# A change to a kernel

A Trainium2 kernel in raw Bass. Each change is traced through the code before it is run; then its result is given, and at the end why.

## The inputs

From the reference program:

~~~python
D_MODEL = 1024
BATCH = 1
SEQ = 256
DEPTH = 2
MIX_WIDTH = D_MODEL
N_MIX_GROUPS = 4
GROUP_WIDTH = MIX_WIDTH // N_MIX_GROUPS
HEAD_DIM = 64
N_HEADS_G = GROUP_WIDTH // HEAD_DIM
NORM_EPS = 1e-6
NEG_INF = -1e30
ROPE_THETA = 500000.0
ROPE_DIMS = HEAD_DIM // 4
RET_THETA = 10000.0
RET_CHUNK = 128
MOBA_BLOCK = 256
MOBA_TOPK = 3
SSM_D_INNER = GROUP_WIDTH
SSM_HEADDIM = 64
SSM_HEADS = SSM_D_INNER // SSM_HEADDIM
SSM_NGROUPS = 2
SSM_D_STATE = 128
SSM_CONV = 4
SSM_CHUNK = 256
SSM_CONV_CH = SSM_D_INNER + 2 * SSM_NGROUPS * SSM_D_STATE
NSA_CMP_BLOCK = 32
NSA_CMP_STRIDE = 16
NSA_CMP_HIDDEN = 256
NSA_SLC_BLOCK = 64
NSA_SLC_TOPK = 16
NSA_WINDOW = 512
NSA_FORCE_BONUS = 1e6
PEER_HEADS = 8
PEER_NKEYS = 128
PEER_EXPERTS = PEER_NKEYS * PEER_NKEYS
PEER_KEY_DIM = 128
PEER_TOPK = 16
PEER_TOKEN_BLOCK = 128
Q_BLOCK = 128
SEQ_MULTIPLE = 256
IN_COLS = sum(w for _, w in IN_SPLITS)
kernel_name = 'hybrid_ret_moba_ssd_nsa_peer'
_drawn_inputs = setup_inputs
def setup_inputs(seed: int = 0) -> dict:
    key = jax.random.key(seed)
    k = jax.random.split(key, 23)
    f32 = jnp.float32
    L = DEPTH
    def normal(kk, shape, scale):
        return scale * jax.random.normal(kk, shape, f32)
    def gain(kk, shape):
        return 1.0 + 0.05 * jax.random.normal(kk, shape, f32)
    flat_cmp = NSA_CMP_BLOCK * HEAD_DIM
    dt0 = jnp.exp(jax.random.uniform(k[7], (L, SSM_HEADS), f32, math.log(1e-3), math.log(1e-1)))
    return {
        'x': normal(k[0], (BATCH, SEQ, D_MODEL), 1.0),
        'norm_mix': gain(k[1], (L, D_MODEL)),
        'w_in': normal(k[2], (L, D_MODEL, IN_COLS), D_MODEL ** -0.5),
        'ret_norm': gain(k[3], (L, GROUP_WIDTH)),
        'ssm_conv_w': normal(k[4], (L, SSM_CONV, SSM_CONV_CH), SSM_CONV ** -0.5),
        'ssm_conv_b': normal(k[5], (L, SSM_CONV_CH), 0.02),
        'ssm_dt_bias': dt0 + jnp.log(-jnp.expm1(-dt0)),
        'ssm_a_log': jnp.log(jax.random.uniform(k[8], (L, SSM_HEADS), f32, 1.0, 16.0)),
        'ssm_d': gain(k[9], (L, SSM_HEADS)),
        'ssm_norm': gain(k[10], (L, SSM_D_INNER)),
        'nsa_pe_k': normal(k[11], (L, NSA_CMP_BLOCK, HEAD_DIM), 0.1),
        'nsa_w1_k': normal(k[12], (L, flat_cmp, NSA_CMP_HIDDEN), flat_cmp ** -0.5),
        'nsa_w2_k': normal(k[13], (L, NSA_CMP_HIDDEN, HEAD_DIM), NSA_CMP_HIDDEN ** -0.5),
        'nsa_pe_v': normal(k[14], (L, NSA_CMP_BLOCK, HEAD_DIM), 0.1),
        'nsa_w1_v': normal(k[15], (L, flat_cmp, NSA_CMP_HIDDEN), flat_cmp ** -0.5),
        'nsa_w2_v': normal(k[16], (L, NSA_CMP_HIDDEN, HEAD_DIM), NSA_CMP_HIDDEN ** -0.5),
        'w_out': normal(k[17], (L, MIX_WIDTH, D_MODEL), MIX_WIDTH ** -0.5),
        'norm_ffn': gain(k[18], (L, D_MODEL)),
        'peer_wq': normal(k[19], (L, D_MODEL, PEER_HEADS * 2 * PEER_KEY_DIM), D_MODEL ** -0.5),
        'peer_keys': normal(k[20], (L, PEER_HEADS, 2, PEER_NKEYS, PEER_KEY_DIM), PEER_KEY_DIM ** -0.5),
        'peer_u': normal(k[21], (L, PEER_EXPERTS, D_MODEL), D_MODEL ** -0.5),
        'peer_v': normal(k[22], (L, PEER_EXPERTS, D_MODEL), PEER_HEADS ** -0.5),
        'norm_final': gain(k[6], (D_MODEL,)),
    }
def setup_inputs(seed=0):
    import zlib
    import numpy as np
    out = dict(_drawn_inputs(seed))
    spreads = {}
    factors = {'nsa_pe_k': 4.192}
    for name, (base, spread) in spreads.items():
        noise = np.random.default_rng([zlib.crc32(name.encode()), seed]).standard_normal(out[name].shape)
        drawn = base * np.exp(spread * noise) if base else spread * noise
        out[name] = jnp.asarray(drawn.astype(out[name].dtype))
    for name, factor in factors.items():
        out[name] = (out[name] * factor).astype(out[name].dtype)
    return out
~~~

## The kernel

This version passes the check below. Parts that the changes do not touch are left out, as marked.

~~~python
from contextlib import ExitStack
import numpy as np
import concourse.bass as bass
from concourse import mybir
F32 = mybir.dt.float32
F32R = mybir.dt.float32r
F16 = mybir.dt.float16
U32 = mybir.dt.uint32
ALU = mybir.AluOpType
ACT = mybir.ActivationFunctionType
AX = mybir.AxisListType
P = 128
DEPTH, SEQ, D = 2, 256, 1024
TT = SEQ // P
DC = D // P
HD, NH = 64, 4
GW = HD * NH
NEG = -1e30
EPS = 1e-6
CONV = 4
CMP_LEN, CMP_STRIDE = 32, 16
NCMP = (SEQ - CMP_LEN) // CMP_STRIDE + 1
CPAD = 32
CHUNKS = CMP_LEN * HD // P
ROPE16 = 16
HEADS, KEYS, TOPK = 8, 128, 16
EXPERTS = KEYS * KEYS
SLOTS = 4
PIECE = 1024
N_XBC, N_PROJ, N_OUT, N_WQ = 3, 18, 4, 8
OUT0 = N_PROJ
WQ0 = OUT0 + N_OUT
PROJ = [0, 1, 2, 3, 4, 5, 6, 11, 12, 13, 14, 15, 16, 17]
SPLIT = PROJ + [OUT0 + k for k in range(N_OUT)] + [WQ0 + k for k in range(N_WQ)]
KEY0 = 2 * (WQ0 + N_WQ)
# ... lines 36 to 42 stand in the diff
W_SCALE = 2.0 ** 15
TILES = EXPERTS // P
V0 = U0 + TILES
PIECES = V0 + TILES
Y_BLOCK = {3: 1, 4: 0, 5: 2, 6: 3, 11: 4, 12: 5, 13: 6, 14: 7, 15: 8, 16: 9, 17: 10}
W1 = 7
GATED = 16
def slot_of(u, k):
    if 11 <= u <= 14:
        return 2 * W1 + 4 * (u - 11) + 2 * k
    return 2 * u + k
def slot_of_w1(m):
    return 2 * W1 + 2 * m + 1
M_PAIRS = ((6, None), (2, None), (0, "ret_norm"), (4, "ssm_norm"))
OUT_BANK = (0, 1, 4, 5)
QT_BANK = (0, 1, 4, 5)
WIDE_BANK = (6, 7, 4, 5)
H_BANK = ((4, 5, 6, 7), (2, 3, 6, 7))
GATE, DT, K_WIN, V_WIN, K_CMP, V_CMP, K_SLC, V_SLC = 0, 12, 128, 192, 256, 320, 384, 448
NSA_Q, MOBA_Q, MOBA_K, MOBA_V, RET_Q, RET_K, RET_V, RET_G, SSM_Z = (256 * i for i in range(2, 11))
YW = 11 * 256
CONSTS = {}
_at = 0
for _name, _width in (("ident", 128), ("tri", 384), ("negk", 384), ("negq", 384), ("gamma", 16),
                      ("cr", 128), ("sr", 128), ("c16", 32), ("s16", 32), ("cmpneg", 64), ("any", 2),
                      ("blkd", 4), ("sum4", 15), ("iota", 129)):
    CONSTS[_name] = (_at, _at + _width)
    _at += _width
NCONST = _at
PARAMS = {}
_at = 0
for _name, _width in (("norm_mix", 8), ("norm_ffn", 8), ("conv_w", 24), ("conv_b", 6), ("ret_norm", 2),
# ... lines 75 to 79 left out
def shape_constants():
    c = np.zeros((P, NCONST), np.float32)
    def put(name, a):
        lo, hi = CONSTS[name]
        c[:, lo:hi] = np.asarray(a, np.float32).reshape(P, hi - lo)
    p = np.arange(P)[:, None]
    t = np.arange(SEQ)
# ... lines 87 to 99 left out
        both = [np.concatenate([co, co], 1), np.concatenate([-si, si], 1)]
# ... lines 101 to 121 left out
def first_direct(q):
    return min(GROUPS, 2 * q + 4)
def direct_tiles(g):
    return HK + 2 * sum(first_direct(q) <= g for q in range(HK // 2))
class Signals:
    def __init__(self, sem):
        self.s_par = sem("s_par")
        self.landed = [sem(f"landed{i}") for i in range(SLOTS)]
        self.piece_done = sem("piece_done")
# ... lines 131 to 133 left out
        self.hi_ready = sem("hi_ready")
        self.hi_used = sem("hi_used")
        self.lo_ready = sem("lo_ready")
# ... lines 137 to 173 left out
        self.folded = sem("folded")
        self.rt_free = sem("rt_free")
        self.gelu_done = sem("gelu_done")
        self.o_ready = sem("o_ready")
        self.w_done = sem("w_done")
        self.w_used = sem("w_used")
        self.w_mul = sem("w_mul")
        self.pair_done = sem("pair_done")
        self.vlo_ready = sem("vlo_ready")
def program(nc, x_t, stream, params, consts, w_last, out_t):
    ctx = ExitStack()
    with ctx:
# ... lines 186 to 223 left out
        X = sb("X", [P, TT, D])
        WF = sb("WF", [P, D])
        ring = sb("ring", [P, SLOTS, PIECE])
        HX = sb("HX", [P, 2, DC, SEQ], F32R)
# ... lines 228 to 230 left out
        G = sb("G", [P, KEYS, SEQ])
# ... lines 232 to 238 left out
        slotT = sb("slotT", [P, 2, SEQ])
# ... lines 240 to 242 left out
        STG = sb("STG", [P, 2, 2, SEQ])
        SQ = sb("SQ", [P, TT, D])
        PS = ctx.enter_context(nc.psum_tensor("PS", [P, 8, 512], F32))
        def cn(name, lo=0, hi=None):
            a, b = CONSTS[name]
            return CN[:, a + lo:(b if hi is None else a + hi)]
        def pr(name, lo=0, hi=None):
            a, b = PARAMS[name]
            return PR[:, a + lo:(b if hi is None else a + hi)]
        ident = cn("ident")
        Gf = G[:, :, :].rearrange("p e t -> p (e t)")
        used = [0]
        def region(width):
            lo = used[0]
            used[0] += width
            assert used[0] <= KEYS * SEQ
            return Gf[:, lo:lo + width]
        Y = region(TT * YW).rearrange("p (t n) -> p t n", t=TT)
        XC = region(6 * SEQ).rearrange("p (b n) -> p b n", b=6)
        XS = region(TT * GW).rearrange("p (t n) -> p t n", t=TT)
        XDT = region(TT * GW).rearrange("p (t n) -> p t n", t=TT)
        T = region(12 * SEQ).rearrange("p (b n) -> p b n", b=12)
# ... lines 265 to 274 left out
        K2 = region(2 * SEQ).rearrange("p (s n) -> p s n", s=2)
# ... lines 276 to 284 left out
        def small(n):
            lo = _s[0]
            _s[0] += n
            assert _s[0] <= 256
            return SM[:, lo:lo + n]
# ... lines 290 to 301 left out
        rbase = 64 * SEQ
        def late(lo, width):
            return Gf[:, rbase + lo:rbase + lo + width]
        QT = late(0, 4096).rearrange("p (b n) -> p b n", b=16)
        S = late(4096, 4096).rearrange("p (t b n) -> p t b n", t=TT, b=16)
# ... lines 307 to 327 left out
        bank = [PS[:, b, :] for b in range(8)]
        def h_part(k, c):
            return bank[H_BANK[k][c // 2]][:, c % 2 * SEQ:(c % 2 + 1) * SEQ]
        with nc.Block() as block:
            @block.sync
            def _(sp):
# ... lines 334 to 337 left out
                for layer in range(DEPTH):
# ... lines 339 to 343 left out
                    for s in range(SLOTS):
                        if layer > 0:
                            sp.wait_ge(last.vlo_ready, TILES - SLOTS + (s - V0) % SLOTS + 1)
# ... lines 347 to 350 left out
                    with sp.Fori(1, U0 // SLOTS + 1) as r:
                        for s in range(SLOTS):
                            sp.wait_ge(L.piece_done, r * SLOTS + (s - SLOTS + 1))
                            sp.dma_start(ring[:, s, :], stream[layer, r * SLOTS + s]).then_inc(L.landed[s], 16)
                    for n in range(SLOTS * (U0 // SLOTS + 1), U0 + SLOTS):
                        sp.wait_ge(L.piece_done, n - SLOTS + 1)
                        sp.dma_start(ring[:, n % SLOTS, :], stream[layer, n]).then_inc(L.landed[n % SLOTS], 16)
                    with sp.Fori(0, TILES // SLOTS) as r:
                        for s in range(SLOTS):
                            sp.wait_ge(L.lo_ready, r * SLOTS + (s + 1))
                            n = U0 + SLOTS + s
                            sp.dma_start(ring[:, n % SLOTS, :], stream[layer, r * SLOTS + n]).then_inc(L.landed[n % SLOTS], 16)
                    with sp.Fori(0, TILES // SLOTS - 1) as r:
                        for s in range(SLOTS):
                            sp.wait_ge(L.vlo_ready, r * SLOTS + (s + 1))
                            n = V0 + SLOTS + s
                            sp.dma_start(ring[:, n % SLOTS, :], stream[layer, r * SLOTS + n]).then_inc(L.landed[n % SLOTS], 16)
                for t in range(TT):
                    sp.wait_ge(f_out, t + 1)
                    sp.dma_start(out_t[:, t, :], X[:, t, :]).then_inc(stored, 16)
                sp.wait_ge(wf_in, 16)
                sp.wait_ge(stored, 16 * TT)
            @block.gpsimd
            def _(pool):
                for layer in range(DEPTH):
                    L = signals[layer]
                    last = signals[layer - 1]
                    nc.gpsimd.memset(BL[:, :, :, NCMP:32], 0.0).then_inc(padded, 1)
                    nc.gpsimd.memset(HV[:, :, :, :, :], 0.0).then_inc(padded, 1)
                    def low(b, slot, done):
                        nc.gpsimd.tensor_tensor(WL[:, b, :], ring[:, slot, :], WH[:, b, :].bitcast(F32),
                                                ALU.subtract).then_inc(done, 1)
                    pieces = [slot_of(u, k) for u in SPLIT for k in range(2)]
                    for q, n in enumerate(pieces):
                        pool.wait_ge(L.mix_hi, q + 1)
                        if q >= 2:
                            pool.wait_ge(L.piece_done, pieces[q - 2] + 1)
                        elif layer > 0:
                            pool.wait_ge(last.piece_done, PIECES - 1 + q)
                        if q == 0:
                            pool.wait_ge(L.diag_ready, TT)
                        if n == 2 * WQ0:
                            pool.wait_ge(L.diag_ready, 2 * TT)
                        low(q % 2, n % SLOTS, L.mix_lo)
                    for k in range(SLOTS):
# ... lines 396 to 406 stand in the diff
                                                ALU.subtract).then_inc(L.gl_ready, 1)
                    with pool.Fori(0, HK // SLOTS) as r:
                        for s in range(SLOTS):
                            low_g(s, r * SLOTS + s, r * SLOTS + (s + 1))
                    pool.wait_ge(L.pair_done, HK // 2)
                    with pool.Fori(HK // SLOTS, TILES // SLOTS) as r:
                        for s in range(SLOTS):
                            low_g(s, r * SLOTS + s, r * SLOTS + (s + 1))
            @block.tensor
            def _(pe):
                for layer in range(DEPTH):
                    L = signals[layer]
                    last = signals[layer - 1]
                    def piece(n):
                        pe.wait_ge(L.landed[n % SLOTS], 16 * (n // SLOTS + 1))
                        return ring[:, n % SLOTS, :]
                    def spin(o, n):
                        for _ in range(n):
                            nc.tensor.matmul(o, ones[:, :], ones[:, :], start=True, stop=True)
                    def h_turn(k):
                        spin(h_part(k, 0)[:, 0:P], 9 if k else 11)
                        pe.wait_ge(L.diag_ready, TT * (k + 1))
                        for c in range(DC):
                            for t in range(TT):
                                o = h_part(k, c)[:, t * P:(t + 1) * P]
                                mm = nc.tensor.matmul(o, X[:, t, c * P:(c + 1) * P], DG[:, t, :], start=True, stop=True)
                            if c % 2 == 1:
                                mm.then_inc(L.h_done, 1)
                    def parts(s):
                        return [W[:, s % 2, :].rearrange("p (c m) -> p c m", c=DC) for W in (WH, WL)]
                    def by_column(u, b, first=0):
                        for k in range(2):
                            q = 2 * SPLIT.index(u) + k
                            o = bank[b][:, k * SEQ:(k + 1) * SEQ]
                            wh, wl = parts(q)
# ... lines 442 to 451 left out
                            mm.then_inc(L.piece_done, 1)
                    def by_token(u, b, k):
# ... lines 454 to 471 left out
                        mm.then_inc(L.piece_done, 1)
                    def project(n, halves=(0, 1)):
                        j = PROJ.index(n)
                        if 0 in halves:
# ... lines 476 to 481 left out
                        else:
                            for k in halves:
# ... lines 484 to 496 left out
                    def scores(a, b, a_first):
# ... lines 498 to 501 left out
                        if a_first:
                            nc.tensor.matmul(o[:, 0:128], a[:, 0:P], b[:, 0:P], start=True, stop=True)
                            mm = nc.tensor.matmul(o[:, 128:384], a[:, P:SEQ], b[:, 0:SEQ], start=True, stop=True)
                        else:
                            nc.tensor.matmul(o[:, 0:256], a[:, 0:P], b[:, 0:SEQ], start=True, stop=True)
                            mm = nc.tensor.matmul(o[:, 256:384], a[:, P:SEQ], b[:, P:SEQ], start=True, stop=True)
# ... lines 508 to 552 left out
                    def compress(m):
# ... lines 554 to 562 left out
                        mm.then_inc(L.piece_done, 1)
# ... lines 564 to 568 left out
                    def acr(pair):
                        for i in range(2):
                            h = 2 * pair + i
                            nc.tensor.matmul(bank[6][:, i * SEQ:(i + 1) * SEQ], DA[:, 0, h, :], tri[:, 0:SEQ],
                                             start=True, stop=False)
                            mm = nc.tensor.matmul(bank[6][:, i * SEQ + P:(i + 1) * SEQ], DA[:, 1, h, :],
                                                  tri[:, SEQ:SEQ + P], start=False, stop=True)
# ... lines 576 to 667 left out
                    def m_turn(k, ready, n):
                        c = M_PAIRS[k][0]
                        pe.wait_ge(ready, n)
# ... lines 671 to 678 left out
                    def out_piece(k, h):
# ... lines 680 to 696 left out
                        if end and h == 1:
# ... lines 698 to 701 left out
                            lowers(1).then_inc(L.piece_done, 1)
                        else:
# ... lines 704 to 707 left out
                            lowers(1).then_inc(L.piece_done, 1)
# ... lines 709 to 732 left out
                    def wide(o, wh, wl, hi, lo, used, first=0):
                        pe.wait_ge(*hi)
                        for c in range(DC):
                            if first:
                                pe.wait_ge(L.hl_ready, first + c)
                            mm = nc.tensor.matmul(o, wh[:, c, :], HX[:, :, c, :], start=(c == 0), stop=False,
                                                  skip_group_check=True)
                        mm.then_inc(used, 1)
                        pe.wait_ge(*lo)
                        for c in range(DC):
                            mm = nc.tensor.matmul(o[:, 0:SEQ], wl[:, c, :], HH[:, c, :], start=False, stop=(c == DC - 1),
                                                  skip_group_check=True)
                        mm.then_inc(L.piece_done, 1)
                    for k in range(2 * N_WQ):
# ... lines 747 to 749 left out
                        wide(bank[QT_BANK[k % 4]], *parts(q), (L.mix_hi, q + 1), (L.mix_lo, q + 1), L.mix_used,
# ... lines 751 to 753 left out
                    for kp in range(N_KEYS):
                        w = piece(KEY0 + kp).rearrange("p (b n) -> p b n", b=8)
                        for t in range(TT):
                            for quad in range(2):
# ... lines 758 to 764 left out
                                mm.then_inc(L.piece_done if t == TT - 1 and quad == 1 else L.key_done, 1)
                                sets_k += 1
                    def experts_in(s, ready):
                        o = bank[4 + s // 2][:, s % 2 * SEQ:(s % 2 + 1) * SEQ]
                        wh, wl = parts(s)
                        pe.wait_ge(L.hi_ready, ready)
                        for c in range(DC):
                            nc.tensor.matmul(o, wh[:, c, :], HH[:, c, :], start=(c == 0), stop=False)
                            mm = nc.tensor.matmul(o, wh[:, c, :], HL[:, c, :], start=False, stop=False)
                        mm.then_inc(L.hi_used, 1)
                        pe.wait_ge(L.lo_ready, ready)
                        for c in range(DC):
                            mm = nc.tensor.matmul(o, wl[:, c, :], HH[:, c, :], start=False, stop=(c == DC - 1))
                        mm.then_inc(L.piece_done, 1)
                    def place(g):
                        for i in range(4):
                            o = bank[6 + g][:, i * P:(i + 1) * P]
                            for a in range(2):
                                mm = nc.tensor.matmul(o, O2[:, 4 * g + i, 0:P], O1[:, 4 * g + i, a * P:(a + 1) * P],
                                                      start=(a == 0), stop=(a == 1))
                        mm.then_inc(L.w_done, 1)
                    for s in range(SLOTS):
                        experts_in(s, s + 1)
                    def rounds_in(lo, hi):
                        with pe.Fori(lo, hi) as r:
                            for s in range(SLOTS):
                                if s % 2 == 0:
                                    pe.wait_ge(L.gelu_done, r * 2 + (s // 2 - 1))
                                experts_in(s, r * SLOTS + (s + 1))
                    def wide_in(s, ready):
                        wide(bank[WIDE_BANK[s]], *parts(s), (L.hi_ready, ready), (L.lo_ready, ready), L.hi_used)
                    def rounds_wide(lo, hi):
                        with pe.Fori(lo, hi) as r:
                            for s in range(SLOTS):
                                pe.wait_ge(L.folded, r * SLOTS + (s - 3 - SLOTS * WIDE_ROUND))
                                wide_in(s, r * SLOTS + (s + 1))
                    rounds_in(1, WIDE_ROUND)
                    for s in range(SLOTS):
                        if s >= 2:
                            pe.wait_ge(L.gelu_done, 2 * WIDE_ROUND - 3 + s)
                        wide_in(s, WIDE_ROUND * SLOTS + s + 1)
                    rounds_wide(WIDE_ROUND + 1, TURN_ROUND)
                    pe.wait_ge(L.key_evac, 8)
                    pe.wait_ge(L.rt_ready, 3 * TT)
                    for k in range(3):
                        for t in range(TT):
                            o = bank[k][:, t * P:(t + 1) * P] if k < 2 else w_whole[:, t, :]
# ... lines 812 to 817 stand in the diff
                        pe.wait_ge(L.o_ready, s + 1)
# ... lines 819 to 833 stand in the diff
                        def product(g, w, t, h, begin, end):
                            return nc.tensor.matmul(bank[2 * t + h], g[:, t * P:(t + 1) * P], w[:, h * 512:h * 512 + 512],
                                                    start=begin, stop=end)
                        def uppers(t):
                            for h in range(2):
                                product(gh, wh, t, h, False, False)
                            product(gl, wh, t, 0, False, False)
                            return product(gl, wh, t, 1, False, False)
                        def lowers(t):
                            product(gh, wl, t, 0, False, last)
                            return product(gh, wl, t, 1, False, last)
                        pe.wait_ge(L.hi_ready, ready + TILES)
                        if first:
                            pe.wait_ge(L.gh_ready, ready)
                            for t in range(TT):
                                for h in range(2):
                                    product(gh, wh, t, h, True, False)
                        pe.wait_ge(L.gl_ready, ready)
                        if first:
                            for t in range(TT):
                                for h in range(2):
                                    mm = product(gl, wh, t, h, False, False)
                            mm.then_inc(L.hi_used, 1)
                            pe.wait_ge(L.vlo_ready, ready)
                            lowers(0)
                            lowers(1).then_inc(L.piece_done, 1)
                        elif last:
                            uppers(0)
                            pe.wait_ge(L.vlo_ready, ready)
                            lowers(0).then_inc(L.half_done, 1)
                            uppers(1).then_inc(L.hi_used, 1)
                            lowers(1).then_inc(L.piece_done, 1)
                        else:
                            uppers(0)
                            uppers(1).then_inc(L.hi_used, 1)
                            pe.wait_ge(L.vlo_ready, ready)
                            lowers(0)
                            lowers(1).then_inc(L.piece_done, 1)
                    pe.wait_ge(L.rt_free, 3)
                    for s in range(SLOTS):
                        experts_out(s, s + 1, first=(s == 0))
                    with pe.Fori(1, TILES // SLOTS - 1) as r:
                        for s in range(SLOTS):
                            experts_out(s, r * SLOTS + (s + 1))
                    for s in range(SLOTS):
                        experts_out(s, TILES - SLOTS + s + 1, last=(s == SLOTS - 1))
                    pe.wait_ge(L.w_used, GROUPS)
            @block.scalar
            def _(act):
# ... lines 883 to 889 left out
                for layer in range(DEPTH):
                    L = signals[layer]
                    last = signals[layer - 1]
                    def rough_root(src, dst, ready, done, n):
                        act.wait_ge(ready, n)
# ... lines 895 to 897 left out
                    def upper(q):
# ... lines 899 to 903 left out
                        elif layer > 0:
                            act.wait_ge(last.hi_used, 2 * TILES - 1 + q)
                            act.wait_ge(last.vlo_ready, TILES - 1 + q)
                        nc.scalar.copy(WH[:, q % 2, :], ring[:, n % SLOTS, :]).then_inc(L.mix_hi, 1)
                    def take(n, next_too=True):
# ... lines 909 to 914 left out
                        act.wait_ge(L.piece_done, slot_of(n, 1) + 1)
# ... lines 916 to 967 left out
                    for s in range(2):
                        nc.scalar.copy(K2[0:HD, s, :], bank[2][0:HD, s * SEQ:(s + 1) * SEQ])
                        cp = nc.scalar.copy(K2[HD:P, s, 0:SEQ - 1], bank[2][HD:P, s * SEQ + 1:(s + 1) * SEQ])
# ... lines 971 to 1005 left out
                    act.wait_ge(L.piece_done, slot_of_w1(7) + 1)
# ... lines 1007 to 1061 left out
                    def high(b, slot):
                        nc.scalar.copy(WH[:, b, :], ring[:, slot, :]).then_inc(L.hi_ready, 1)
                    def gelu(dst, b):
                        nc.scalar.activation(dst, bank[4 + b].rearrange("p (e n) -> p e n", e=2),
                                             ACT.Gelu).then_inc(L.gelu_done, 1)
                    def high_k(k):
                        act.wait_ge(*arrival(U0 + k))
                        if k >= 2:
                            act.wait_ge(L.hi_used, k - 1)
                            act.wait_ge(L.lo_ready, k - 1)
# ... lines 1072 to 1074 left out
                        high(k % 2, (U0 + k) % SLOTS)
                    def high_r(r, s):
                        q, n = arrival(U0 + s)
                        act.wait_ge(q, r * 16 + n)
                        act.wait_ge(L.hi_used, r * SLOTS + (s - 1))
                        act.wait_ge(L.lo_ready, r * SLOTS + (s - 1))
                        high(s % 2, (U0 + s) % SLOTS)
                    def high_v(r, s):
                        q, n = arrival(V0 + s)
                        act.wait_ge(q, r * 16 + n)
                        act.wait_ge(L.hi_used, r * SLOTS + (TILES + s - 1))
                        act.wait_ge(L.vlo_ready, r * SLOTS + (s - 1))
                        high(s % 2, (U0 + s) % SLOTS)
                    for k in range(2):
                        high_k(k)
                    for k in range(8):
                        kp, t, quad = k // 4, k // 2 % 2, k % 2
                        if k % 4 == 3:
                            act.wait_ge(L.piece_done, KEY0 + kp + 1)
                        else:
                            act.wait_ge(L.key_done, 3 * kp + k % 4 + 1)
                        nc.scalar.copy(S[:, t, 8 * kp + 4 * quad:8 * kp + 4 * quad + 4, :],
                                       bank[k % 4].rearrange("p (b n) -> p b n", b=4)).then_inc(L.key_evac, 1)
                    for k in (2, 3):
                        high_k(k)
                    act.wait_ge(L.piece_done, U0 + 2)
                    gelu(G[:, 0:2, :], 0)
                    def rounds_gelu(lo, hi):
                        with act.Fori(lo, hi) as r:
                            for s in range(SLOTS):
                                high_r(r, s)
                                if s == 1:
                                    act.wait_ge(L.piece_done, r * SLOTS + U0)
                                    gelu(G[:, bass.ds(r * SLOTS - 2, 2), :], 1)
                                if s == 3:
                                    act.wait_ge(L.piece_done, r * SLOTS + (U0 + 2))
                                    gelu(G[:, bass.ds(r * SLOTS, 2), :], 0)
# ... lines 1112 to 1118 stand in the diff
                    high_k(w0)
                    high_k(w0 + 1)
                    act.wait_ge(L.piece_done, U0 + w0)
                    gelu(G[:, w0 - 2:w0, :], 1)
                    high_k(w0 + 2)
                    high_k(w0 + 3)
                    act.wait_ge(L.folded, 2)
                    gelu_wide(G[:, w0:w0 + 2, :])
                    with act.Fori(WIDE_ROUND + 1, HK // SLOTS) as r:
                        for s in range(SLOTS):
                            high_r(r, s)
                            if s == 1:
                                act.wait_ge(L.folded, r * SLOTS - w0)
                                gelu_wide(G[:, bass.ds(r * SLOTS - 2, 2), :])
                            if s == 3:
# ... lines 1134 to 1140 stand in the diff
                        if cut < SEQ:
                            nc.scalar.activation(G[:, lo:lo + 2, cut:SEQ], src[:, :, cut:SEQ], ACT.Gelu)
                        if q >= 2:
                            act.wait_ge(L.pair_done, q - 1)
                        nc.scalar.activation(STG[:, q % 2, :, 0:cut], src[:, :, 0:cut], ACT.Gelu).then_inc(L.gelu_done, 1)
                    def keep(g):
                        n = direct_tiles(g)
                        w = bank[6 + g % 2].rearrange("p (i e) -> p e i", i=4)
                        act.wait_ge(L.w_mul, g + 1)
                        nc.scalar.mul(G[:, n:TILES, 4 * g:4 * g + 4], w[:, n:TILES, :], 1 / W_SCALE).then_inc(L.w_used, 1)
                    high_k(HK)
                    high_k(HK + 1)
                    act.wait_ge(L.folded, N_WIDE)
                    gelu_wide(G[:, HK - 2:HK, :])
                    for q in range(HK // 2):
                        if q < HK // 2 - 1:
                            for e in range(2):
                                high_k(HK + 2 * q + 2 + e)
                                keep(2 * q + e)
                            gelu_pair(q)
                    def high_g(s, tile):
                        nc.scalar.copy(GH[:, s, :], G[:, tile, :]).then_inc(L.gh_ready, 1)
                    def high_v0(k):
                        act.wait_ge(*arrival(V0 + k))
                        act.wait_ge(L.hi_used, TILES + k - 1)
                        if k >= 2:
                            act.wait_ge(L.vlo_ready, k - 1)
                        else:
                            act.wait_ge(L.lo_ready, TILES + k - 1)
                        high(k % 2, (U0 + k) % SLOTS)
                    keep(GROUPS - 2)
                    high_v0(0)
                    keep(GROUPS - 1)
                    act.wait_ge(L.w_used, GROUPS)
                    act.wait_ge(L.hi_used, TILES)
                    high_g(0, 0)
                    gelu_pair(HK // 2 - 1)
# ... lines 1178 to 1181 left out
                    def rounds_out(lo, hi):
                        with act.Fori(lo, hi) as r:
# ... lines 1184 to 1186 left out
                    rounds_out(1, HK // SLOTS - 1)
                    act.wait_ge(L.pair_done, HK // 2)
                    rounds_out(HK // SLOTS - 1, TILES // SLOTS - 1)
                    for s in range(SLOTS):
                        high_v0(TILES - SLOTS + s)
                        if s < SLOTS - 1:
                            high_g(s + 1, TILES - SLOTS + s + 1)
# ... lines 1194 to 1199 left out
            def _(dve):
                nc.vector.memset(ones[:, :], 1.0).then_inc(s_ones, 1)
                n = [0]
                for layer in range(DEPTH):
# ... lines 1204 to 1307 left out
                    for u in range(N_XBC):
                        dve.wait_ge(L.piece_done, 2 * u + 2)
# ... lines 1310 to 1315 left out
                        for late in range(1, CONV):
                            for k in range(2):
                                b = 2 * u + k
                                ins = V.scalar_tensor_tensor(out=XC[:, b, late:SEQ], in0=src[:, k, 0:SEQ - late],
                                                             scalar=w[:, b, CONV - 1 - late:CONV - late],
                                                             in1=XC[:, b, late:SEQ], op0=ALU.mult, op1=ALU.add)
# ... lines 1322 to 1371 left out
                    def decays(pair):
                        dve.wait_ge(L.acr_done, pair + 1)
                        for i in range(2):
                            h = 2 * pair + i
                            V.scalar_tensor_tensor(out=SEG[:, h, 0:256], in0=bank[6][:, i * SEQ:(i + 1) * SEQ],
                                                   scalar=acs[:, h:h + 1], in1=cn("negk", 0, 256),
                                                   op0=ALU.subtract, op1=ALU.add)
                            V.scalar_tensor_tensor(out=SEG[:, h, 256:384], in0=bank[6][:, i * SEQ + P:(i + 1) * SEQ],
# ... lines 1380 to 1492 left out
                    dve.wait_ge(L.piece_done, 2 * WQ0 - 1)
# ... lines 1494 to 1497 left out
                    dve.wait_ge(L.piece_done, 2 * WQ0)
                    add_x(1, 1, OUT_BANK[3])
                    norm(1, "norm_ffn")
                    def halves(dst, b):
                        return V.tensor_reduce(dst, bank[b].rearrange("p (a n) -> p n a", a=2), AX.X, ALU.add)
                    for k in range(2 * N_WQ):
                        dve.wait_ge(L.piece_done, 2 * WQ0 + k + 1)
                        halves(QT[:, k, :], QT_BANK[k % 4]).then_inc(L.qt_evac, 1)
                    def fold(k):
                        dve.wait_ge(L.piece_done, U0 + k + 1)
                        halves(G[:, k, :], WIDE_BANK[k % 4]).then_inc(L.folded, 1)
# ... lines 1509 to 1559 left out
                    for k in range(SLOTS * WIDE_ROUND, SLOTS * TURN_ROUND):
                        fold(k)
                    for k in range(2):
                        dve.wait_ge(rt_tr, 3 * layer + k + 1)
                        V.tensor_copy(slotT[:, k, :], bank[k][:, 0:SEQ]).then_inc(L.rt_free, 1)
# ... lines 1565 to 1567 left out
                    V.scalar_tensor_tensor(out=w_part[1], in0=w_whole, scalar=W_SCALE, in1=WB[:, :, :], op0=ALU.mult,
                                           op1=ALU.subtract).then_inc(L.rt_free, 1)
                    dve.wait_ge(L.rt_free, 3)
                    def one_hot(g):
                        for i in range(4):
                            t, slot = 4 * g + i, g % 2 * 4 + i
                            V.tensor_scalar(O2[:, slot, 0:3 * IC].rearrange("p (a b) -> p a b", a=3), iota3[:, :, 0:IC],
                                            slotT[:, 1, t:t + 1], None, ALU.is_equal)
                            parts = PS[:, 2 + t // P, 0:2 * P].rearrange("p (a n) -> p a n", a=2)[:, :, t % P]
                            ins = V.scalar_tensor_tensor(out=O1[:, slot, :].rearrange("p (a n) -> p a n", a=2),
                                                         in0=bc(iota1, 1, 2), scalar=slotT[:, 0, t:t + 1],
                                                         in1=bc(parts, 2, P), op0=ALU.is_equal, op1=ALU.mult)
                        ins.then_inc(L.o_ready, 1)
                    def weigh(g):
                        n = direct_tiles(g)
                        w = bank[6 + g % 2].rearrange("p (i e) -> p e i", i=4)
                        dve.wait_ge(L.w_done, g + 1)
                        if n > HK:
                            dve.wait_ge(L.gelu_done, n // 2)
                        acts = G[:, 0:n, 4 * g:4 * g + 4]
                        V.scalar_tensor_tensor(out=acts, in0=w[:, 0:n, :], scalar=1 / W_SCALE, in1=acts, op0=ALU.mult,
                                               op1=ALU.mult).then_inc(L.w_mul, 1)
                    def weigh_pair(q):
                        cut, lo = 4 * first_direct(q), HK + 2 * q
                        dve.wait_ge(L.gelu_done, lo // 2 + 1)
                        dve.wait_ge(L.w_used, first_direct(q))
                        acts = G[:, lo:lo + 2, 0:cut]
                        V.tensor_tensor(acts, acts, STG[:, q % 2, :, 0:cut], ALU.mult).then_inc(L.pair_done, 1)
                    def low_v(k):
                        dve.wait_ge(L.hi_ready, TILES + k + 1)
                        dve.wait_ge(L.piece_done, V0 + k - 1)
                        V.tensor_tensor(WL[:, k % 2, :], ring[:, (U0 + k) % SLOTS, :], WH[:, k % 2, :].bitcast(F32),
                                        ALU.subtract).then_inc(L.vlo_ready, 1)
                    for k in range(SLOTS * TURN_ROUND, SLOTS * TURN_ROUND + 4):
                        fold(k)
                    one_hot(0)
                    for k in range(SLOTS * TURN_ROUND + 4, SLOTS * TURN_ROUND + 8):
                        fold(k)
                    one_hot(1)
# ... lines 1607 to 1618 stand in the diff
                    for k in range(1, SLOTS):
                        low_v(k)
                    with dve.Fori(1, TILES // SLOTS) as r:
                        for s in range(SLOTS):
                            dve.wait_ge(L.hi_ready, r * SLOTS + (TILES + s + 1))
                            dve.wait_ge(L.piece_done, r * SLOTS + (V0 + s - 1))
                            V.tensor_tensor(WL[:, s % 2, :], ring[:, (U0 + s) % SLOTS, :], WH[:, s % 2, :].bitcast(F32),
                                            ALU.subtract).then_inc(L.vlo_ready, 1)
                    dve.wait_ge(L.half_done, 2)
                    for k in range(4):
                        if k == 2:
                            dve.wait_ge(L.piece_done, PIECES)
                        add_x(k // 2, k % 2, k)
                dve.wait_ge(signals[DEPTH - 1].sq_ready, 8)
                nc.vector.scalar_tensor_tensor(out=mean, in0=ssum[:, :, 0], scalar=EPS, in1=ssum[:, :, 1], op0=ALU.add,
                                               op1=ALU.add).then_inc(f_var, 1)
                dve.wait_ge(f_var, 1)
                dve.wait_ge(f_rs, 1)
                nc.vector.reciprocal(rs, root).then_inc(f_step, 1)
                dve.wait_ge(f_step, 1)
                nc.vector.tensor_tensor(nt, rs, rs, ALU.mult).then_inc(f_step, 1)
                dve.wait_ge(f_step, 2)
                nc.vector.scalar_tensor_tensor(out=nt, in0=nt, scalar=-0.5, in1=mean, op0=ALU.mult,
                                               op1=ALU.mult).then_inc(f_step, 1)
                dve.wait_ge(f_step, 3)
                nc.vector.scalar_tensor_tensor(out=rs, in0=nt, scalar=1.5, in1=rs, op0=ALU.add,
                                               op1=ALU.mult).then_inc(f_step, 1)
                dve.wait_ge(f_step, 4)
                dve.wait_ge(wf_in, 16)
                for t in range(TT):
                    nc.vector.scalar_tensor_tensor(out=X[:, t, :], in0=X[:, t, :], scalar=rs[:, t:t + 1], in1=WF[:, :],
                                                   op0=ALU.mult, op1=ALU.mult).then_inc(f_out, 1)
def by_column(w):
    L, k, n = w.shape
    return w.reshape(L, DC, P, n // P, P).transpose(0, 3, 2, 1, 4).reshape(L, n // P, P, PIECE)
def by_token(w):
    L = w.shape[0]
    return w.reshape(L, 2, DC // 2, P, 256).transpose(0, 1, 3, 2, 4).reshape(L, 2, P, PIECE)
def lay_out(inp):
    f = {k: np.asarray(v) for k, v in inp.items()}
    L = DEPTH
# ... lines 1660 to 1686 left out
    u = f["peer_u"].reshape(L, TILES, P, DC, P).transpose(0, 1, 4, 3, 2)
    stream[:, U0:V0] = u.reshape(L, TILES, P, PIECE)
    stream[:, V0:] = f["peer_v"].reshape(L, TILES, P, PIECE)
    params = np.zeros((L, P, NPARAM), np.float32)
    def put(name, a):
        lo, hi = PARAMS[name]
        params[:, :, lo:hi] = a.reshape(a.shape[0], P, hi - lo)
# ... lines 1694 to 1712 left out
def kernel(**inputs):
# ... lines 1714 to 1722 left out
    return out.transpose(1, 0, 2).reshape(1, SEQ, D)
~~~

## The check

Each version is built for the chip and then run in the instruction-level simulator with its race detector on. The run must end, and the outputs must be finite and agree with the reference within bounds. A version can fail by a data race, a semaphore race, a deadlock, NaN or inf, wrong values, a read of memory that it has not written, or a refusal by the build. The simulator fills memory that was never written with NaN and refuses most reads of bytes that still belong to an earlier tile. The race detector takes semaphore waits and drains, with what follows from them, as order. Queue order serves between TensorE's matmuls and transposes, except in the row-tile case below; on another engine it does not order a compute instruction's write after an earlier compute instruction's read, whatever the distance. It also counts as data races, when nothing orders them, two engines on one PSUM bank and 32-partition quadrant, reads included; two matmuls from different row tiles of one tiling mode into one bank and quadrant; and two Pool instructions in which different Q7 cores both read or both write the same 16 partitions, the cores being counted from each operand's start partition. A wait on an engine's compute instruction covers its earlier compute instructions. Most reads of SBUF or PSUM bytes last written under another tensor's name are refused, padding included.

## Change 1, to the kernel above

~~~diff
--- before.py
+++ after.py
@@ -36,7 +36,8 @@
 N_KEYS = 2
 U0 = KEY0 + N_KEYS
 HK = KEYS // 2
-EXP_ROUND, WIDE_ROUND, TURN_ROUND = 9, 10, 12
+EXP_ROUND, WIDE_ROUND, TURN_ROUND = 9, 9, 12
+ODD_ROUNDS = 16
 N_WIDE = HK - SLOTS * WIDE_ROUND
 GROUPS = SEQ // 4
 OW, IC, IW = 132, 43, 44
@@ -396,11 +397,24 @@
                         pool.wait_ge(L.hi_ready, k + 1)
                         pool.wait_ge(L.piece_done, U0 + k - 1 if k >= 2 else KEY0 + k - 1)
                         low(k % 2, (U0 + k) % SLOTS, L.lo_ready)
-                    with pool.Fori(1, TILES // SLOTS) as r:
+                    with pool.Fori(1, HK // SLOTS) as r:
                         for s in range(SLOTS):
                             pool.wait_ge(L.hi_ready, r * SLOTS + (s + 1))
                             pool.wait_ge(L.piece_done, r * SLOTS + (U0 + s - 1))
                             low(s % 2, (U0 + s) % SLOTS, L.lo_ready)
+                    def weigh_pair(q):
+                        cut, lo = 4 * first_direct(q), HK + 2 * q
+                        pool.wait_ge(L.gelu_done, lo // 2 + 1)
+                        pool.wait_ge(L.w_used, first_direct(q))
+                        acts = G[:, lo:lo + 2, 0:cut]
+                        nc.gpsimd.tensor_tensor(acts, acts, STG[:, q % 2, :, 0:cut], ALU.mult).then_inc(L.pair_done, 1)
+                    for g in range(GROUPS):
+                        k = HK + g
+                        pool.wait_ge(L.hi_ready, k + 1)
+                        pool.wait_ge(L.piece_done, U0 + k - 1)
+                        low(k % 2, (U0 + k) % SLOTS, L.lo_ready)
+                        if g % 2 == 1 and g >= 5:
+                            weigh_pair((g - 5) // 2)
                     def low_g(s, tile, value):
                         pool.wait_ge(L.gh_ready, value)
                         nc.gpsimd.tensor_tensor(GL[:, s, :], G[:, tile, :], GH[:, s, :].bitcast(F32),
@@ -812,6 +826,9 @@
                             mm = nc.tensor.transpose(o, RT[:, t, k, :], ident)
                         mm.then_inc(rt_tr, 1)
                     rounds_wide(TURN_ROUND, HK // SLOTS)
+                    def odd_wide(s, ready):
+                        wide(bank[s // 2], *parts(s), (L.hi_ready, ready), (L.lo_ready, ready), L.hi_used)
+                    pe.wait_ge(L.rt_free, 2)
                     for s in range(SLOTS):
                         if s % 2 == 0:
                             pe.wait_ge(L.folded, N_WIDE - 1 + s // 2)
@@ -819,15 +836,22 @@
                         if s >= 2:
                             pe.wait_ge(L.w_used, s - 1)
                         place(s % 2)
-                        experts_in(s, HK + s + 1)
-                    with pe.Fori(1, HK // SLOTS) as r:
+                        if s % 2 == 0:
+                            experts_in(s, HK + s + 1)
+                        else:
+                            odd_wide(s, HK + s + 1)
+                    with pe.Fori(1, ODD_ROUNDS) as r:
                         for s in range(SLOTS):
                             if s % 2 == 0:
                                 pe.wait_ge(L.gelu_done, r * 2 + (HK // 2 + s // 2 - 1))
                             pe.wait_ge(L.o_ready, r * SLOTS + (s + 1))
                             pe.wait_ge(L.w_used, r * SLOTS + (s - 1))
                             place(s % 2)
-                            experts_in(s, r * SLOTS + (HK + s + 1))
+                            if s % 2 == 0:
+                                experts_in(s, r * SLOTS + (HK + s + 1))
+                            else:
+                                pe.wait_ge(L.folded, r * 2 + (N_WIDE + s // 2 - 1))
+                                odd_wide(s, r * SLOTS + (HK + s + 1))
                     def experts_out(s, ready, first=False, last=False):
                         wh, wl = WH[:, s % 2, :], WL[:, s % 2, :]
                         gh, gl = GH[:, s, :], GL[:, s, :]
@@ -1112,7 +1136,6 @@
                     rounds_gelu(1, EXP_ROUND)
                     act.wait_ge(rt_sub, TT * (layer + 1))
                     nc.scalar.activation(VC[:, :, :, :], VC[:, :, :, :], ACT.Exp).then_inc(rt_exp, 1)
-                    rounds_gelu(EXP_ROUND, WIDE_ROUND)
                     def gelu_wide(acts):
                         nc.scalar.activation(acts, acts, ACT.Gelu).then_inc(L.gelu_done, 1)
                     w0 = WIDE_ROUND * SLOTS
@@ -1134,7 +1157,10 @@
                                 act.wait_ge(L.folded, r * SLOTS + (2 - w0))
                                 gelu_wide(G[:, bass.ds(r * SLOTS, 2), :])
                     def gelu_pair(q):
-                        act.wait_ge(L.piece_done, U0 + HK + 2 * q + 2)
+                        if q < 2 * ODD_ROUNDS:
+                            act.wait_ge(L.folded, N_WIDE + q + 1)
+                        else:
+                            act.wait_ge(L.piece_done, U0 + HK + 2 * q + 2)
                         src = bank[4 + q % 2].rearrange("p (e n) -> p e n", e=2)
                         lo = HK + 2 * q
                         cut = 4 * first_direct(q)
@@ -1607,12 +1633,17 @@
                     for k in range(SLOTS * TURN_ROUND + 8, HK):
                         fold(k)
                     dve.wait_ge(L.gelu_done, HK // 2)
+                    def fold_odd(q):
+                        dve.wait_ge(L.piece_done, U0 + HK + 2 * q + 2)
+                        halves(bank[4 + q % 2][:, SEQ:2 * SEQ], q % 2).then_inc(L.folded, 1)
                     for g in range(GROUPS):
                         weigh(g)
+                        if g % 2 == 0 and 2 <= g <= 4 * ODD_ROUNDS:
+                            fold_odd(g // 2 - 1)
                         if g + 2 < GROUPS:
                             one_hot(g + 2)
-                        if g % 2 == 1 and g >= 5:
-                            weigh_pair((g - 5) // 2)
+                    fold_odd(HK // 2 - 1)
+                    dve.wait_ge(L.pair_done, HK // 2 - 2)
                     weigh_pair(HK // 2 - 2)
                     low_v(0)
                     weigh_pair(HK // 2 - 1)
~~~

### Trace

1. Hunks.
- H1: `WIDE_ROUND` 10 → 9, so `N_WIDE` = 64 − 36 = 28 and `w0` = 36; `ODD_ROUNDS` = 16.
- H2: Pool's U loop stops at tile 63; tiles 64..127 are unrolled; Pool gains `weigh_pair` for q = 0..29 (G, STG, `gelu_done`, `w_used`, `pair_done`).
- H3: `odd_wide` writes `bank[s // 2]` (banks 0, 1); PE gains `wait_ge(L.rt_free, 2)`.
- H4: odd s uses `odd_wide`; trips r ≥ 1 wait on `folded`.
- H5: `rounds_gelu(9, 10)` removed.
- H6: `gelu_pair` waits on `folded` instead of `piece_done`.
- H7: DVE gains `fold_odd` (reads bank q%2, writes upper half of bank 4+q%2), loses pairs 0..29, gains `wait_ge(L.pair_done, 30)`.

2. Constants. HK = 64, GROUPS = 64, TILES = 128. `Fori(1, 16)` equals the old `HK // SLOTS`. `q < 32` holds for every q, so `gelu_pair` always takes the `folded` branch.

3. H1, H5. ACT `rounds_gelu(1, 9)` ends at tiles 32,33 (`gelu_done` 17). The removed loop would be empty. `high_k(36)`, `high_k(37)`, wait `piece_done` U0+36, gelu of tiles 34,35 gives 18. PE first wide round, banks (6,7,4,5): s=2 waits `2*9−3+2` = 17 (bank 4), s=3 waits 18 (bank 5); both match. Folds run k = 36..63, 28 increments. `rounds_wide`: tile k waits `folded` k−39, the fold of k−4 on the same bank. DVE reaches fold(36) only after lines 1509–1559, which are left out, as is what feeds `rt_sub`.

4. Banks 0, 1. Earlier readers are the two `slotT` copies, each `.then_inc(L.rt_free, 1)`; the new PE wait for 2 covers both. The third increment comes later on the same DVE queue. `one_hot` reads banks 2, 3, untouched by `odd_wide`.
Reuse: tile 64+2q+1 goes to bank q%2, last read by `fold_odd(q−2)`, which makes `folded` 28+q−1. The wait is `2r + 27 + s//2`; with q = 2r + s//2 that is 27+q. r=1, s=1: 29 = fold_odd(0). r=15, s=3: 58 = fold_odd(29). Matches.

5. `fold_odd(q)` writes `bank[4+q%2][:, 256:512]` as fp32 with one PSUM input: legal. It waits `piece_done` U0+64+2q+2, meaning tile 64+2q+1 finished; the even tile's matmuls into the same bank came earlier on PE. Is the previous reader, `gelu_pair(q−2)`, ordered? PE waits `gelu_done` 2r+31+s//2 = 31+q before the even tile; `gelu_pair(j)` yields 33+j, so that is pair q−2. It follows through `piece_done`. For q = 0, 1 the previous readers are fold(62), fold(63); PE waits `folded` 27, 28 and the order again follows through `piece_done`. The next PE write, tile 64+2(q+2), waits `gelu_pair(q)`, which waited `folded` 29+q. Its `start=True` matmul overwrites the lower half only.

6. Count of `fold_odd`: g = 2,4,..,62 gives q = 0..30, then 31 after the loop. Total `folded` = 60; `gelu_pair(31)` waits 28+31+1 = 60.

7. Cycles in the steady loop. PE step g: needs `o_ready` g+1, `w_used` g−1, place, then tile 64+g. DVE iteration g (even): weigh(g), fold_odd(g/2−1) needing tile 64+g−1, one_hot(g+2). Tile 64+g−1 needs `hi_ready` from `high_k(64+g−1)`, issued on ACT before keep(g−3), and `lo_ready` from Pool iteration g−1.
ACT: `gelu_pair(q)` follows keep(2q+1) and needs fold_odd(q) in DVE iteration 2q+2, behind weigh(2q+2). That waits `w_done` 2q+3 (PE place: `gelu_done` 32+q = pair q−1, `w_used` 2q+1, `o_ready` from iteration 2q) and `gelu_done` n//2. n counts q' with 2q'+4 ≤ g; at g = 2q+2, q' ≤ q−1, n//2 = 32+q: pair q−1. At g = 62, q = 30: q' ≤ 29, needs 62 = pair 29. At g = 63: q' = 30 gives 64 > 63, again 62. No cycle.

8. Pool. `weigh_pair(q)` sits after low of tile 64+2q+5 and needs `gelu_done` 33+q and `w_used` 2q+4 (keep(2q+3)). ACT reaches keep(2q+3) after `high_k(64+2q+5)`, whose waits `lo_ready` 64+2q+4 are met earlier on Pool; keep needs weigh(2q+3), behind fold_odd(q), needing only tile 64+2q+1. `gelu_pair(q+2)` waits `pair_done` q+1; Pool's path to it needs `hi_ready` for 64+2q+5, issued before gelu_pair(q+1). Last: q = 29 at g = 63 needs keep(61), inside the ACT loop. No cycle. Operands are SBUF, all starting at partition 0.

9. G and STG hazards. Pair q touches tiles 64+2q..+1, tokens 0..4(2q+4). weigh(g) includes these tiles only for g ≥ 2q+4, tokens from 4g upward: disjoint. keep(g < 2q+4) writes are covered by `w_used`; STG write by `gelu_done`; STG reuse by `pair_done` q−1.

10. `pair_done` now has two incrementers. Pool gives 1..30. DVE waits 30, then gives 31 and 32, so values stay unique. `gelu_pair(31)` waits 30, the end of pair 29 on the same STG slot. Waits for 32 by Pool and ACT cover Pool's 30 through the DVE wait.

11. Tail. `experts_out(0, first)` writes banks 0..3 with `start=True`. Its waits: `rt_free` 3, `hi_ready` 129, `gh_ready` 1. Banks 0, 1 now have late readers: fold_odd(30) reads bank 0 in DVE iteration 62, fold_odd(31) reads bank 1 after the loop.
`gh_ready` 1 comes from `high_g(0, 0)`, after ACT waits `w_used` 64 and `hi_used` 128. keep(63) waited `w_mul` 64, weigh(63), which follows fold_odd(30) on DVE; also `gelu_pair(30)` waited `folded` 59. Bank 0 is covered.

12. Bank 1. Is fold_odd(31) ordered before `product(gh, wh, 0, 1, True, False)` into `bank[1]`? On DVE it is issued after weigh(63), so `w_mul` 64 does not cover it. ACT waits `folded` 60 only in `gelu_pair(31)`, which stands after `high_g(0, 0)`. `high_v0(0)` waits `hi_used` 127 and `lo_ready` 127, and the increments behind these carry nothing from fold_odd(31). PE itself waits `folded` at most 58. `gl_ready` and `vlo_ready` are waited after the four first products. No printed wait orders the read before the write.
The read waits `piece_done` U0+128; PE proceeds directly from that last matmul to `experts_out`, where `gh_ready` 1 may already hold, since `hi_used` 128 fires mid-tile 127. The Trainium skill, PSUM page, states that two engines on one bank and quadrant collide, and here the matmul also overwrites the data being reduced.

13. Remaining. Banks 2, 3: the last one_hot(63) precedes weigh(63), covered by `w_mul` 64. Bank 5: fold_odd(31)'s write is covered for `gelu_pair(31)` by step 6. No new allocation.

14. Weighing. Counts agree and no cycle was found in the printed lines; the earlier start of wide rounds depends partly on left-out lines. The one fault traced is the unordered pair on bank 1: DVE's read in fold_odd(31) against TensorE's first `experts_out` write, met at the end of layer 0's U phase. The forecast is a data race there.

Verdict before the run: it fails with a data race (chance of passing: 6 in 100).

### Result

The version failed with a data race.

~~~text
PsumBankConflict: PSUM bank conflict (core 0): DVE READ(PS) and the earlier PE WRITE(PS) both use PSUM bank 1, partitions 0-31, and nothing orders them: the earlier instruction is PE instruction #4484 and engine DVE is only synchronized with PE instructions through #4482.
Prior Instruction I-4023 :  PE Matmult out=[dt.float32@PS_set+512:[[4096, 128], [1, 512]]] in=[dt.float32r@WH_set+512:[[2048, 128], [1, 512]], dt.float32r@HX_set+2048:[[4096, 128], [1, 128]]] start_tensor_calc=True stop_tensor_calc=False tile_size=(128, 128) tile_position=(0, 0) 
Current Instruction I-10985 : DVE TensorReduce wait:S[piece_done_0]>=190 out=[dt.float32@PS_set+2816:[[4096, 128], [1, 256]]] in=[dt.float32@PS_set+512:[[4096, 128], [1, 256], [256, 2]]] op=AluOpType.add axis=AxisListType.X  update:S[folded_0]++1
~~~

## Trying a fix

Step 12 found it. `piece_done_0` >= 190 is U0+128, so DVE I-10985 is `fold_odd(31)` reading bank 1; PE I-4023 into PS+512 is the first `product(gh, wh, 0, 1, True, False)`. PE must wait for `folded` 60 before `experts_out`.

~~~diff
--- before.py
+++ after.py
@@ -895,4 +895,5 @@
                             lowers(1).then_inc(L.piece_done, 1)
                     pe.wait_ge(L.rt_free, 3)
+                    pe.wait_ge(L.folded, N_WIDE + HK // 2)
                     for s in range(SLOTS):
                         experts_out(s, s + 1, first=(s == 0))
~~~

The count 28 + 32 = 60 is reached only by `fold_odd(31)`, so its read of bank 1 precedes every output product. That fold needs `piece_done` 190, `w_done` 64 and `gelu_done` 62, all available without `experts_out`, so no cycle appears. The remaining risk lies in the V phase and layer 1, which the stopped run never completed, and in the handover of `pair_done` from Pool to DVE. The printed waits order both, so a pass is likely. Chance of passing: 87 in 100.

The patched version passed the check.

The patched version passed, so PE's wait for `folded` 60 closes the bank 1 fault; it was not run on a chip. The patch cures it and keeps all of the change. It gives up the overlap of the first bank 0 product with the last fold; the wait could also stand just before the first bank 1 product. "The printed waits order both" leans, for layer 1, partly on left-out lines.

## Why change 1 failed

The rule is in the Trainium skill, "PSUM — Partial Sum Buffer": two engines on one bank and quadrant need an order. On a chip two accesses that overlap raise `PSUM_COLLISION`, and a product written before the fold has read the bank leaves it overwritten sums (not run).

Before the change, banks 0 and 1 had the two `slotT` copies as their last readers in this phase, and PE's wait for `rt_free` 3 ahead of `experts_out` covered them. The odd tiles then went to banks 4 and 5.

The trace in hindsight. Step 12 decided it: it set `fold_odd(31)`'s read of bank 1 against the first `experts_out` write into that bank and tested each PE wait, finding none that carries the fold.

Step 3 left the earlier wide rounds open because of left-out lines; the patched version keeps `WIDE_ROUND` = 9, so the check accepts them in the simulator. Step 3's removed loop and step 10's two incrementers of `pair_done` also stand in the patched version.

To carry over. When a change lends a PSUM bank to a new producer and reader, take the last read of that bank, above all one peeled off after the loop, and find the wait that orders it before the next phase's first matmul into the bank.
